# A change to a kernel

A Trainium2 kernel in Tile. Each change is traced through the code before it is run; then its result is given, and at the end why.

## The inputs

From the reference program:

~~~python
D_MODEL = 1024
BATCH = 1
SEQ = 256
DEPTH = 2
GRID_W = 64
CTX_LEN = 256
EPS = 1e-6
N_HEADS = 8
HEAD_DIM = 64
V_DIM = 2 * HEAD_DIM
QK_W = N_HEADS * 2 * HEAD_DIM
ATTN_W = N_HEADS * V_DIM
ROPE_HALF = HEAD_DIM // 2
ROPE_BASE = 10000.0
Q_BLOCK = 128
POOL_SIZES = (2, 4, 8, 16)
N_POOL_GROUPS = 4
POOL_W = D_MODEL
POOL_G = POOL_W // N_POOL_GROUPS
CONV_W = D_MODEL
CONV_K = 3
N_BRANCH = 3
N_MOD = 6
N_KEYS = 128
N_EXPERTS = N_KEYS * N_KEYS
PEER_HEADS = 8
PEER_TOPK = 16
PEER_QDIM = 256
PEER_HALF = PEER_QDIM // 2
PEER_CHUNK = 128
Q_OFF = 0
K_OFF = Q_OFF + QK_W
V_OFF = K_OFF + QK_W
POOL_OFF = V_OFF + ATTN_W
CIN_OFF = POOL_OFF + POOL_W
CB_OFF = CIN_OFF + CONV_W
CC_OFF = CB_OFF + CONV_W
GATE_OFF = CC_OFF + CONV_W
IN_W = GATE_OFF + N_BRANCH * D_MODEL
RET_HEADS = (3 * D_MODEL // 8) // HEAD_DIM
MOBA_HEADS = (3 * D_MODEL // 8) // HEAD_DIM
CONV_GROUPS = (D_MODEL // 4) // HEAD_DIM
RET_WIDTH = RET_HEADS * HEAD_DIM
MOBA_WIDTH = MOBA_HEADS * HEAD_DIM
def setup_inputs(seed=0):
    out = dict(first_inputs(seed))
    for name, value in second_inputs(seed + 1).items():
        if name != "x":
            out[name + "_2"] = value
    return out
def setup_inputs(seed=0):
    import zlib
    import numpy as np
    out = dict(_drawn_inputs(seed))
    spreads = {}
    factors = {'q_norm_g': 4.801,
     'k_norm_g': 4.751,
     'attn_norm_g': 3.327,
     'pool_scale': 2.853,
     'ffn1_norm_2': 4.408,
     'mix_norm_2': 2.769,
     'conv_b_2': 3.161,
     'conv_ln_g_2': 34.615,
     'conv_ln_b_2': 31.696,
     'ffn2_norm_2': 5.445,
     'final_norm_2': 7.434}
    for name, (base, spread) in spreads.items():
        noise = np.random.default_rng([zlib.crc32(name.encode()), seed]).standard_normal(out[name].shape)
        drawn = base * np.exp(spread * noise) if base else spread * noise
        out[name] = __import__('jax').numpy.asarray(drawn.astype(out[name].dtype))
    for name, factor in factors.items():
        out[name] = (out[name] * factor).astype(out[name].dtype)
    return out
~~~

## The kernel

This version passes the check below. Parts that the changes do not touch are left out, as marked.

~~~python
import math
from contextlib import ExitStack
import numpy as np
import concourse.bass as bass
import concourse.tile as tile
from concourse import mybir
from concourse._compat import with_exitstack
F32 = mybir.dt.float32
F32R = mybir.dt.float32r
F16 = mybir.dt.float16
I32 = mybir.dt.int32
U32 = mybir.dt.uint32
# ... lines 13 to 16 left out
NL = 2
# ... lines 18 to 32 left out
XA, XB = 6,1
GATES = (4, 5, 6, 7, 0, 1, 2, 3)
EARLY = 6
P2 = 1500
def mod_slots(ct, b):
    return (16 + (ct - 1) * 2 + b - 1,) if ct and b else ()
def gate_slots(k, b):
    i = 2 * k + b
    return (30, 31) if i == 0 else (31 + i,) if i < 9 else ()
LATE = [i for i in range(16, 118) if i % 2 or i % 20 == 0]
def mod_late(i):
    n = LATE.index(i)
    return (0, 40 + n) if n < 8 else (1, n - 8)
START = ([("mod", 0, u) for u in (0, 1, 2, 3, 8, 9, 10, 11, 4, 5)] + [("conv", 0, 0)] + [("mod", 0, u) for u in (6, 7)]
         + [("conv", 0, 1)] + [("mod", 0, u) for u in (12, 13, 14, 15)] + [("conv", 0, 2)])
def ffn_down(n):
    return [] if n in (0, NFF - 1) else [n - 1] if n < NFF else [NFF - 2, NFF - 1]
def plan():
    order = []
    def qkv(l, p):
        for u in range(2):
            order.append(("v", l, p * 2 + u))
        for u in range(4):
            order.append(("qk", l, p * 4 + u))
    order.extend(START)
    for l in range(NL):
        for ct in range(8):
            for b in range(3):
                if l or ct:
                    order.append(("conv", l, ct * 3 + b))
                if l == 0:
                    order.extend(("modt", 0, n) for n in mod_slots(ct, b))
        for k, n in enumerate(GATES):
            for b, u in enumerate((("gate", l, 16 + n), ("co", l, n))):
# ... lines 67 to 86 stand in the diff
            order.append(("wq", l, u))
        for i in range(128):
            order.append(("u", l, i))
            if l == 0 and i in LATE:
                order.append(("modt",) + mod_late(i))
        for i in range(128):
            order.append(("vv", l, i))
    for l in range(NL):
        def ffn(w):
            for n in range(NFF + 1):
                if n < NFF:
                    order.append(("f%dg" % w, l, n))
                    order.append(("f%du" % w, l, n))
                for u in ffn_down(n):
                    order.append(("f%dd" % w, l, u))
        ffn(1)
        for u in range(7):
            order.append(("t2", l, u))
        for u in range(24):
            order.append(("n2", l, u))
        for u in O2_ORDER:
# ... lines 108 to 113 stand in the diff
    def __init__(self, nc, pool, order, arrays, raw_bufs=5, hl_bufs=3, ahead=2):
        self.nc, self.pool, self.order, self.arrays = nc, pool, order, arrays
        self.rb, self.hb, self.ahead = raw_bufs, hl_bufs, ahead
        self.side = None
        self.more, self.limit = (None, 0), 0
        self.own = {}
        self.p = self.nd = self.ns = self.nh = 0
        self.raw, self.hi, self.hl = {}, {}, {}
        self.pool_every = 0
        self.pre = {}
    def _ap(self, i):
        k, l, u = self.order[i]
        a = self.arrays[k]
        return a[l, u]
    def extend(self, pool, bufs, upto):
        self.more, self.limit = (pool, bufs), self.order.index(upto)
    def early(self, pool, units):
        for key in units:
            i = self.order.index(key)
            assert i >= self.nd
            self.pre[i] = pool
    def early_load(self, key):
        i = self.order.index(key)
        raw = self.pre[i].tile([128, 1024], F32, name="er", bufs=1)
        a = self._ap(i)
        self.nc.sync.dma_start(raw[:, :a.shape[1]], a)
        self.pre[i] = (self.pre[i], raw, a.shape[1])
    def early_split(self, key):
        pool, raw, w = self.pre[self.order.index(key)]
        h = pool.tile([128, 1024], F32R, name="eh", bufs=EARLY)
        self.nc.scalar.activation(h[:, :w], raw[:, :w], AF.Copy)
        lo = pool.tile([128, 1024], F32R, name="el", bufs=EARLY)
        self.nc.vector.tensor_sub(lo[:, :w], raw[:, :w], h[:, :w].bitcast(F32))
        self.pre[self.order.index(key)] = (h, lo)
# ... lines 148 to 150 left out
        live = [x[2] for x in self.raw.values()]
        pool, bufs = self.more
# ... lines 153 to 157 left out
        t = (pool if extra else self.pool).tile([128, 1024], F32, name="raw", bufs=bufs if extra else self.rb)
        self.nc.sync.dma_start(t[:, :w], a)
        self.raw[i] = (t, w, extra)
# ... lines 161 to 172 left out
    def _low(self, i):
# ... lines 174 to 176 left out
        on_pool = self.pool_every and i % self.pool_every == 0
# ... lines 178 to 182 left out
    def _split(self, i):
        return self.order[i][0] != "modt" and i not in self.pre
    def pump(self, ahead=None):
        n = len(self.order)
        ahead = self.ahead if ahead is None else ahead
        while self.ns < n and sum(k >= self.p for k in self.hl) < ahead:
            self._loads()
            while self.nh < min(n, self.nd) and sum(k >= self.p for k in self.hi) < 2:
# ... lines 191 to 193 left out
            if self._split(self.ns):
                self._low(self.ns)
            self.ns += 1
        self._loads()
    def _loads(self):
        while self.nd < len(self.order) and self._load(self.nd):
            self.nd += 1
    def next(self, kind, l, u, ahead=None):
        assert self.order[self.p] == (kind, l, u), (self.order[self.p], (kind, l, u))
# ... lines 203 to 213 left out
class Side:
# ... lines 215 to 218 left out
        self.slot = [0.0] * 4
# ... lines 220 to 281 left out
    def tick(self, dt):
        self.now += dt
        while True:
            while any(x[0] <= self.now for x in self.lates):
# ... lines 286 to 304 left out
    def drain(self):
        while self.lanes or self.lates:
            self.step()
@with_exitstack
def tile_dit_peer_conformer(ctx: ExitStack, tc: tile.TileContext, A, out):
    nc = tc.nc
    consts = ctx.enter_context(tc.tile_pool(name="consts", bufs=1))
    strm = ctx.enter_context(tc.tile_pool(name="strm", bufs=2))
    psum = ctx.enter_context(tc.tile_pool(name="psum", bufs=4, space=bass.MemoryType.PSUM))
# ... lines 314 to 316 left out
        return psum.tile([128, 512], F32, name="pA", bufs=4)
# ... lines 318 to 320 left out
        return psum.tile([128, 512], F32, name="pB", bufs=4)
    W = Stream(nc, strm, plan(), A)
# ... lines 323 to 373 left out
    def mod_unit(l, c, u, bank):
# ... lines 375 to 377 left out
        h, lo = W.next("mod", l, c * 4 + u)
# ... lines 379 to 394 left out
    def mod_tile(l, n, S, junk):
        raw = W.next("modt", l, n)
# ... lines 397 to 426 left out
    def two_rows(pool, upd, halves, tiles, ss, bufs=2):
# ... lines 428 to 439 left out
    def norm_rows(pool, tiles, ss, bufs=2, act=True):
# ... lines 441 to 452 left out
        xfs, held = {}, {}
# ... lines 454 to 509 left out
    def tproj(key, X, T, bank=None, mid=None):
        h, lo = W.next(*key)
# ... lines 512 to 524 left out
    def ktile_acc(acc, kind, l, units, stat_of, first, last):
        for k, u in enumerate(units):
            end = last and k == len(units) - 1
            w = W.next(kind, l, u)
# ... lines 529 to 536 left out
    def mixer(l, kp, norm_ctx=None, convs=None):
        last = l == NL - 1
        lam_init = 0.8 - 0.6 * math.exp(-0.3 * l)
        T = 256 if last else 512
        nt = T // 128
        ns = T // 256
        with ExitStack() as st:
# ... lines 544 to 550 left out
            ups = [mp.tile([128, ns, 272], F32, name=f"upad{i}") for i in range(2)]
# ... lines 552 to 572 left out
            if l == 0:
                W.extend(phase.enter_context(tc.tile_pool(name="raw1", bufs=1)), XB, ("gate", 0, 16 + GATES[0]))
# ... lines 575 to 585 left out
            for ct in range(8):
# ... lines 587 to 594 left out
                nc.vector.tensor_mul(u[:, :, 8:264], ph[:, :T].rearrange("p (s t) -> p s t", t=256),
                                     cs.rearrange("p (s t) -> p s t", t=256))
                pb = proj(2)
                y = m1.tile([128, ns, 256], F32, name="tmpb", bufs=2)
                nc.vector.tensor_scalar(y, u[:, :, 7:263], pc(l, "cw", ct), None, op0=OP.mult)
                for k in (1, 2):
                    nc.vector.scalar_tensor_tensor(y, u[:, :, 7 + k:263 + k], pc(l, "cw", k * 8 + ct), y,
                                                   op0=OP.mult, op1=OP.add)
                yf = y.rearrange("p s t -> p (s t)")
                nc.vector.scalar_tensor_tensor(yf, yf, 0.5, pb[:, :T], op0=OP.mult, op1=OP.mult)
                split(CG[0][:, ct], CG[1][:, ct], yf)
                if l == 1 and ct < 2:
                    norm_ctx[ct]()
                if l == 1 and ct == 2:
                    W.pool_every = 0
                if l == 0 and ct == 0:
                    nc.scalar.activation(S, S, AF.Silu)
                    nc.gpsimd.dma_start(sb_d, S[0:1].rearrange("p s k -> p (s k)"))
            tables()
            def sig(pool, key, tag="sig"):
                p = tproj(key, X, T)
                g = pool.tile([128, T], F32, name=tag, bufs=2 if tag == "sig" else 4)
                nc.scalar.activation(g, p[:, :T], AF.Tanh, scale=0.5)
                use("a", T)
                return g
            for k, n in enumerate(GATES):
                g = sig(m1, ("gate", l, 16 + n))
                md(gate_slots(k, 0))
                pco = tproj(("co", l, n), CG, T)
                md(gate_slots(k, 1))
                nc.vector.scalar_tensor_tensor(merged[:, n], g, 1.0, pco[:, :T], op0=OP.add, op1=OP.mult)
# ... lines 626 to 632 stand in the diff
                def post_a(t):
                    busy.add(t)
                    n0 = 256 if (last and t >= 2) else 0
                    g0 = n0 // 64
                    ng = 8 - g0
                    q = qk[t]
                    s2 = m2.tile([128, 512], F32, name="qsq", bufs=1)
                    nc.scalar.activation(s2[:, n0:], q[:, n0:], AF.Square)
                    yield "a", 512
                    s8 = tiny.tile([128, 8], F32, name="s8", bufs=4)
                    nc.vector.tensor_reduce(s8[:, g0:], s2[:, n0:].rearrange("p (g d) -> p g d", d=64), axis=AX.X, op=OP.add)
                    nc.vector.tensor_scalar(s8[:, g0:], s8[:, g0:], 1.0 / 64, EPS, op0=OP.mult, op1=OP.add)
# ... lines 645 to 651 stand in the diff
                    q = qk[t]
                    q3 = q[:, n0:].rearrange("p (g d) -> p g d", d=64)
                    nc.vector.tensor_mul(q3, q3, R.pop(("p", t))[:, :, None].to_broadcast([128, ng, 64]))
                    k0 = n0 // 256
                    q4 = q[:, n0:].rearrange("p (q g d) -> p q g d", d=64, g=4)
                    if t < 2:
                        s2 = m2.tile([128, 512], F32, name="qsq", bufs=1)
                        b2 = s2.rearrange("p (q g d) -> p q g d", d=64, g=4)
                        for hf in range(2):
                            nc.vector.tensor_mul(b2[:, :, :, hf * 32:hf * 32 + 32], q4[:, :, :, 32 - hf * 32:64 - hf * 32],
# ... lines 662 to 671 stand in the diff
                    QT[hh] = [m2.tile([128, T], F32R, name="qt" + x, bufs=2) for x in "HL"]
                    KT[hh] = [m2.tile([128, 512], F32R, name="kt" + x, bufs=2) for x in "HL"]
                    bs = []
                    for c, n in ((cq, nt), (ck, 4)):
                        b = bankB()
                        for t in range(n):
                            nc.tensor.transpose(b[:, t * 128:(t + 1) * 128], qk[t][:, c], ident)
                        bs.append(b[:, :n * 128])
                    pre_done.add((p, hh))
                    yield "e", 0
                    for dst, b in zip((QT[hh], KT[hh]), bs):
                        yield from split2(*dst, b, 512)
                def scores(hh, s, qts):
                    k0 = 256 * s
                    nk = 512 - k0
                    nq = len(qts)
                    bs = [bankB() for _ in range(2)]
                    for n, qt in enumerate(qts):
                        q0 = s * 256 + qt * 128
                        for a_, b_, st, en in ((0, 0, True, False), (0, 1, False, False), (1, 0, False, True)):
                            for i in range(2):
                                r = slice(i * 64, i * 64 + 64)
                                nc.tensor.matmul(bs[i][:, n * nk:(n + 1) * nk], QT[hh][a_][r, q0:q0 + 128],
                                                 KT[hh][b_][r, k0:512], start=st, stop=en)
                    yield "e", 0
                    sm = tiny.tile([128, 4, 2, 2], F32, name="sm", bufs=4)
                    e = m2.tile([128, 2, 2, 256], F32, name="e", bufs=3)
                    ev = e.rearrange("p i a b -> p i (a b)")
# ... lines 700 to 706 stand in the diff
                            nc.scalar.activation(ev[:, i, c], bs[i][:, c], AF.Exp, bias=sm[:, 1, i, n:n + 1],
                                                 scale=0.125, accum_out=sm[:, 2, i, n:n + 1])
                    yield "a", 1400 * nq * nk // 512
                    nc.vector.reciprocal(sm[:, 3, :, :nq], sm[:, 2, :, :nq])
                    nc.vector.tensor_scalar(sm[:, 3, 1, :nq], sm[:, 3, 1, :nq], nlam, None, op0=OP.mult)
                    for n, qt in enumerate(qts):
                        c = slice(n * nk, (n + 1) * nk)
                        nc.vector.tensor_scalar(ev[:, 0, c], ev[:, 0, c], sm[:, 3, 0, n:n + 1], None, op0=OP.mult)
                        nc.vector.scalar_tensor_tensor(ev[:, 0, c], ev[:, 1, c], sm[:, 3, 1, n:n + 1], ev[:, 0, c],
                                                       op0=OP.mult, op1=OP.add)
                        E[hh, s, qt] = ev[:, 0, c]
                    yield "v", 1200 * nq * nk // 512 + 200
                def trans(hh, s):
                    nkt = 4 - 2 * s
                    AT[hh, s] = [m2.tile([128, nkt, 256], F32R, name=f"at{s}{x}") for x in "HL"]
                    bs = []
                    for k2 in range(nkt // 2):
                        b = bankB()
                        for j in range(2):
                            for qt in range(2):
                                kk = (k2 * 2 + j) * 128
                                nc.tensor.transpose(b[:, j * 256 + qt * 128:j * 256 + qt * 128 + 128],
                                                    E[hh, s, qt][:, kk:kk + 128], ident)
                        bs.append(b.rearrange("p (j q) -> p j q", j=2))
                    yield "e", 0
                    for k2, br in enumerate(bs):
                        yield from split2(*[x[:, k2 * 2:k2 * 2 + 2] for x in AT[hh, s]], br, 512)
                def outp(hh, s):
                    nkt = 4 - 2 * s
                    if hh not in OT:
                        OT[hh] = m2.tile([128, T], F32, name="ot", bufs=4)
                        SQ[hh] = m2.tile([128, T], F32, name="sq", bufs=1)
                    po = bankB()
                    for kt in range(nkt):
                        vt = s * 2 + kt
                        e0 = hh * 128
                        mm3(po[:, :256], (vh[:, vt, e0:e0 + 128], vl[:, vt, e0:e0 + 128]),
                            (AT[hh, s][0][:, kt], AT[hh, s][1][:, kt]), kt == 0, kt == nkt - 1)
                    c = slice(s * 256, s * 256 + 256)
                    yield "e", 0
                    nc.scalar.activation(SQ[hh][:, c], po[:, :256], AF.Square)
                    nc.scalar.activation(OT[hh][:, c], po[:, :256], AF.Copy)
                    yield "a", 600
                def sums(hh):
                    pr = bankB()
                    for t in range(nt):
                        nc.tensor.matmul(pr[:, t:t + 1], SQ[hh][:, t * 128:(t + 1) * 128], ones, start=True, stop=True)
                    yield "e", 0
                    r = R[hh] = tiny.tile([128, nt], F32, name=f"rs{nt}")
# ... lines 756 to 762 stand in the diff
                        nc.tensor.transpose(pb[:, t * 128:(t + 1) * 128], R[hh][:, t:t + 1].to_broadcast([128, 128]), ident)
                    an = OT[hh]
                    yield "e", 0
                    nc.vector.scalar_tensor_tensor(an, OT[hh], ang, pb[:, :T], op0=OP.mult, op1=OP.mult)
                    yield "v", T
                    attns[2 * p + hh] = an
                if not last:
                    steps = [(post_a, 0), (post_a, 1), (post_b, 0), (post_a, 2), (post_b, 1), (post_a, 3), (post_b, 2), (post_b, 3), (pre, 0), (scores, 0, 0, (0,)), (scores, 0, 1, (0, 1)), (scores, 0, 0, (1,)), (pre, 1), (trans, 0, 1),
                             (scores, 1, 0, (0,)), (trans, 0, 0), (outp, 0, 1), (scores, 1, 1, (0, 1)), (outp, 0, 0),
                             (scores, 1, 0, (1,)), (sums, 0), (trans, 1, 1), (cast, 0), (trans, 1, 0), (outp, 1, 1),
                             (outp, 1, 0), (sums, 1), (cast, 1)]
                else:
                    steps = [(post_a, 0), (post_a, 1), (post_b, 0), (post_a, 2), (post_b, 1), (post_a, 3), (post_b, 2), (post_b, 3), (pre, 0), (scores, 0, 0, (0,)), (pre, 1), (scores, 0, 0, (1,)), (scores, 1, 0, (0,)), (trans, 0, 0),
                             (scores, 1, 0, (1,)), (outp, 0, 0), (trans, 1, 0), (sums, 0), (outp, 1, 0), (cast, 0),
                             (sums, 1), (cast, 1)]
                at = {}
                def seen(k):
                    return lambda: k in emitted
                def after(*keys):
                    return lambda: max(at.get(k, INF) for k in keys)
                for f, *a in steps:
                    hh = a[0]
                    if f is post_a:
                        d = (0.0, lambda: not busy, 0, 0.0, 0.8, 0.0)
                    elif f is post_b:
                        d = (after((post_a, hh)), lambda: not busy, 0, 0.0, 0.8, 0.0)
                    elif f is pre:
                        d = (after(*((post_b, t) for t in range(4))), seen((p - 1, "s", hh)), 2, 0.0, 1.3, 213.0 * (nt + 4))
                    elif f is scores:
                        s_, nq = a[1], len(a[2])
                        d = (after((pre, hh)), lambda: live[0] < 3 and (p - 1, "s", 1) in emitted, 2, 0.0, 1.3,
                             6 * nq * (512 - 256 * s_) / 2.4)
# ... lines 795 to 800 left out
                    elif f is sums:
                        d = (after(*((outp, hh, z) for z in range(ns))), None, 1, 0.0, 0.6, 107.0 * nt)
                    else:
                        d = (after((sums, hh)), None, 1, 0.0, 1.0, 213.0 * nt)
# ... lines 805 to 821 left out
            emitted = {(-1, "s", 0), (-1, "s", 1), (-1, "o", 1), (-1, "c")}
            merged_ = set()
            live = [0]
            attns, pre_done = {}, set()
            def qkv(p):
                nv = 3 if last else 2
                while p >= nv and (p - nv, "o", 1) not in emitted:
                    side.step()
                vh = m2.tile([128, 4, 256], F32R, name="vh", bufs=nv)
                vl = m2.tile([128, 4, 256], F32R, name="vl", bufs=nv)
                bv = [bankA() for _ in range(2)]
                wv = [W.next("v", l, p * 2 + u, 1) for u in range(2)]
                for t in range(4):
                    c = slice(t * 128, t * 128 + 128)
                    for d in range(8):
                        j = (d % 4) * 256
                        mm3(bv[t // 2][:, t % 2 * 256:t % 2 * 256 + 256], (X[0][:, d, c], X[1][:, d, c]),
                            [x[:, j:j + 256] for x in wv[d // 4]], d == 0, d == 7)
                        tick(3 * 256 / 2.4)
                for i in range(2):
                    split(vh[:, 2 * i:2 * i + 2], vl[:, 2 * i:2 * i + 2], bv[i].rearrange("p (t e) -> p t e", t=2))
                    use("a", 512)
                    use("v", 512)
                bk = [bankA() for _ in range(4)]
                for u in range(4):
                    h, lo = W.next("qk", l, p * 4 + u)
                    for t in range(4):
                        n0 = 256 if (last and t >= 2) else 0
                        for j in range(2):
                            d = u * 2 + j
                            c = slice(t * 128, t * 128 + 128)
                            w0 = j * 512
# ... lines 854 to 860 stand in the diff
                    n0 = 256 if (last and t >= 2) else 0
                    q = m2.tile([128, 512], F32, name=f"qk{t}", bufs=2) if last else hres[t // 2][:, (t % 2) * 512:(t % 2) * 512 + 512]
                    if t % 2:
                        nc.vector.tensor_copy(q[:, n0:], bk[t][:, n0:])
                    else:
                        nc.scalar.activation(q[:, n0:], bk[t][:, n0:], AF.Copy)
                    use("v" if t % 2 else "a", 512 - n0)
                    qk.append(q)
                return qk, vh, vl
            def finish(g):
                while side.active(g):
                    side.step()
            def gates(n, tag="sig"):
                return [sig(m2, ("gate", l, n + j), tag) for j in range(2)]
            def merge(p, gs=None):
                gs = gs or gates(2 * p)
                finish(gens[p])
                for j in range(2):
                    n = 2 * p + j
                    g = gs[j]
                    nc.vector.scalar_tensor_tensor(g, g, 1.0, attns.pop(n), op0=OP.add, op1=OP.mult)
                    nc.gpsimd.tensor_add(merged[:, n], merged[:, n], g)
                    use("v", T)
                    use("p", T)
                merged_.add(p)
            def chain(n, PL):
                lo_w = (2, 4, 8, 16)[n] // 2
                hi_w = lo_w - 1
                for j in range(2):
                    u = ups[j]
                    yield (0.0, lambda: (n, j) in pooled, 0, 0.0, 0.0, 0.0)
                    c_, a0, a1 = u, 0, 272
                    for lev in range(n + 1):
                        nx = m2.tile([128, ns, 272], F32, name=f"ps{lev % 2}")
                        b0, b1 = (1, 0) if lev == 0 else (1 << (lev - 1), 1 << (lev - 1))
                        nc.gpsimd.tensor_add(nx[:, :, a0 + b0:a1 - b1], c_[:, :, a0:a1 - b0 - b1], c_[:, :, a0 + b0 + b1:a1])
                        a0, a1 = a0 + b0, a1 - b1
                        c_ = nx
                    m = m2.tile([128, ns, 272], F32, name=f"ps{(n + 1) % 2}")[:, :, 0:256]
                    yield (side.use("p", (n + 1) * 280 * ns), None, 0, 0.0, 0.0, 0.0)
                    nc.vector.scalar_tensor_tensor(m, c_[:, :, 8:264], 1.0 / (2 * lo_w), u[:, :, 8:264], op0=OP.mult, op1=OP.subtract)
                    for e0, ew, ic in ((0, lo_w, 0), (256 - hi_w, hi_w, 8)):
                        if ew == 0:
                            continue
                        ed = icnt[:, n * 16 + ic:n * 16 + ic + ew]
                        nc.gpsimd.tensor_mul(m[:, :, e0:e0 + ew], c_[:, :, 8 + e0:8 + e0 + ew], ed[:, None, :].to_broadcast([128, ns, ew]))
                        nc.gpsimd.tensor_sub(m[:, :, e0:e0 + ew], m[:, :, e0:e0 + ew], u[:, :, 8 + e0:8 + e0 + ew])
                    side.use("v", 256 * ns)
                    yield (side.use("p", 200), None, 0, 0.0, 0.0, 0.0)
                    plh, pll = [z[:, j].rearrange("p (s t) -> p s t", t=256) for z in PL]
                    nc.scalar.activation(plh, m, AF.Copy)
                    yield (side.use("a", T), None, 0, 0.0, 0.0, 0.0)
                    nc.vector.tensor_sub(pll, m, plh.bitcast(F32))
                    side.use("v", T)
            pooled = set()
            gens = []
            def start(p):
# ... lines 918 to 924 stand in the diff
                    use("a", T)
                    use("v", T)
            for n in range(4):
                PL = [m2.tile([128, 2, T], F32R, name="plH"), m2.tile([128, 2, T], F32R, name="plL")]
                for j in range(2):
                    ct = 2 * n + j
                    pp = tproj(("pool", l, ct), X, T)
                    u = ups[j]
                    nc.scalar.activation(u[:, :, 8:264], pp[:, :T].rearrange("p (s t) -> p s t", t=256), AF.Copy)
                    use("a", T)
                    pooled.add((n, j))
# ... lines 936 to 946 stand in the diff
                for g in gs:
                    nc.vector.tensor_scalar(g, g, 0.5, 0.5, op0=OP.mult, op1=OP.add)
                    use("v", T)
                finish(ch)
                h, lo = W.next("pw", l, n)
                for j in range(2):
                    pp = bankA()
                    for c in range(2):
                        o = c * 256 + j * 128
                        mm3(pp[:, :T], (h[:, o:o + 128], lo[:, o:o + 128]), (PL[0][:, c], PL[1][:, c]), c == 0, c == 1)
                    tick(6 * T / 2.4)
                    tm = gs[j]
                    nc.vector.scalar_tensor_tensor(tm, pp[:, :T], pc(l, "psc", 2 * n + j), gs[j], op0=OP.mult, op1=OP.mult)
# ... lines 960 to 967 stand in the diff
                    d = u * 2 + j
                    ts = slice(t * 128, t * 128 + 128)
                    mm3(bk[t], (X[0][:, d, ts], X[1][:, d, ts]),
                        [x[:, j * 512:(j + 1) * 512] for x in w], d == 0, d == 7)
                    tick(3 * 512 / 2.4)
            bks = []
            for c in range(2 if last else 1):
                bks.append([bankA() for _ in range(nt)])
                for u in range(3):
                    w = W.next("wo", l, c * 4 + u)
                    for t in range(nt):
                        wo_mm(t, u, w, c, bks[c])
            merge(3, g3)
            side.drain()
            cur["side"] = W.side = None
            W.pool_every = 0
            phase.close()
            keys = kp.enter_context(tc.tile_pool(name=f"keys{l}", bufs=1, side="right")).tile([128, 16, 128], F32, name="keys")
            m3 = phase.enter_context(tc.tile_pool(name=f"mixc{l}", bufs=1))
            hs = list(hres)
            if not last:
                W.own[W.order.index(("wq", l, 0))] = (m3, 1)
                for i in range(2):
                    nc.sync.dma_start(hres[i], A["x"][i * 128:(i + 1) * 128, :])
                for i in range(2):
                    t = m3.tile([128, D], F32, name=f"hcw{i}")
                    nc.scalar.dma_start(t, A["ctx"][i * 128:(i + 1) * 128, :])
                    hs.append(t)
            for n in (6, 7):
                split(X[0][:, n, :T], X[1][:, n, :T], merged[:, n])
            rows = [gate_row(m3, l, 2, s) for s in range(ns)]
            for i in range(0, 16, 4):
                nc.scalar.dma_start(keys[:, i:i + 4].rearrange("p a b -> p (a b)"), A["keys"][l][:, i * 128:(i + 4) * 128])
            ss = [new_ss() for _ in range(ns)]
            def upd(t, c):
                h_update(m3, ss[t // 2], t, bks[c][t], slice(c * 512, c * 512 + 512), c, rows[t // 2], hs[t])
            if last:
                held = [W.next("wo", l, c * 4 + 3, 1) for c in range(2)]
                for t in range(nt):
                    for c in range(2):
                        wo_mm(t, 3, held[c], c, bks[c])
            else:
                w = W.next("wo", l, 3)
                for t in range(nt):
                    wo_mm(t, 3, w, 0, bks[0])
                for t in range(nt):
                    upd(t, 0)
                bks.append([bankA() for _ in range(nt)])
                held = {}
                for u in range(4):
                    held[u] = W.next("wo", l, 4 + u)
                    for t in range(nt if u < 2 else 0):
                        wo_mm(t, u, held[u], 1, bks[1])
                def last_mm(t=nt - 1):
                    for u in (2, 3):
                        wo_mm(t, u, held[u], 1, bks[1])
                for t in range(nt - 1):
                    last_mm(t)
            early = []
            def fill(u, s):
                if u == s == 0:
                    for i in range(2):
                        nc.scalar.dma_start(hc_d[i], hs[2 + i])
                if s == 0:
                    early.append((bankA(), W.next("wq", l, u, 2 - u)))
                wq_mm(*early[u], slice(s * 256, s * 256 + 256))
            seg_tail(m3, ns, upd, (0, 1) if last else (1,), hs, ss, mod_ab(l, "n2g", 3), "AABBBBAA" if last else "BBBB",
                     *((None, None) if last else (fill, last_mm)))
            phase.close()
            return keys, early
    def wq_mm(p, w, cs):
        for d in range(8):
            mm3(p[:, cs], [x[:, d * 128:(d + 1) * 128] for x in w], [x[:, d, cs] for x in X], d == 0, d == 7)
            tick(3 * 256 / 2.4)
    def seg_tail(pool, ns, upd, halves, hs, ss, ab, banks, fill=None, then=None):
        xs = two_rows(pool, upd, halves, hs[0:2], ss[0], 2 if fill is None else 4)
        def rest(*ts):
            for t in ts:
                for dh in halves:
# ... lines 1047 to 1053 stand in the diff
        rest(2)
        norm_cols(pool, xs, ab[0], 0, 3, banks, then)
        rest(3)
        xs = norm_rows(pool, hs[2:4], ss[1], 4)
        for k in range(2):
            fill(k, 0)
        norm_cols(pool, xs, ab[1], 256)
        for k in range(2):
            fill(k, 1)
    iota16 = consts.tile([128, 16], F32, name="iota16")
    nc.gpsimd.iota(iota16, pattern=[[1, 16]], base=0, channel_multiplier=0, allow_small_or_imprecise_dtypes=True)
    def peer(l, hcp, kp, keys, early):
        last = l == NL - 1
        T = 256 if last else 512
        nt = T // 128
        ns = T // 256
        TB = 32
        ntb = T // TB
        CI = 2048 // T
        gel_d = [dram.tile([128, CI, T], F32, name=f"gel{l}_{c}") for c in range(128 // CI)]
        g_d = dram.tile([ntb, 128, 128, TB], F32, name=f"gmat{l}")
        hs = list(hres)
        later = None
        with ExitStack() as st:
            pp = st.enter_context(tc.tile_pool(name=f"peer{l}", bufs=1))
            IT = pp.tile([128, 2, T], F16, name="IT")
            GT = pp.tile([128, 2, T], F16, name="GT")
            GN = pp.tile([128, nt, 128], F32, name="GN")
            IN = pp.tile([128, nt, 2, 128], F32, name="IN")
            iota = pp.tile([128, 128, 2], F16, name="iota")
            nc.gpsimd.iota(iota, pattern=[[1, 128], [0, 2]], base=0, channel_multiplier=0, allow_small_or_imprecise_dtypes=True)
            iotac = pp.tile([128, 128], F16, name="iotac")
# ... lines 1086 to 1096 left out
            sv = tk.tile([128, nt, 16, 16], F32, name="sv")
            si = tk.tile([128, nt, 16, 16], U32, name="si")
            qs = {}
            def topk_keys():
                for c in range(16):
                    while c not in qs or (c < 2 and c + 1 not in qs):
# ... lines 1103 to 1105 left out
                    for t in range(nt):
# ... lines 1107 to 1109 left out
                    for t in range(nt):
# ... lines 1111 to 1124 left out
            side = cur["side"] = W.side = Side(24 * T / 2.4 / (nt + 1.3), ring)
            side.add(select())
            W.pool_every = 1
# ... lines 1128 to 1132 left out
            def route():
                for t in range(nt):
# ... lines 1135 to 1169 left out
                sm = tk.tile([128, nt, 8], F32, name="smx")
                for t in range(nt):
# ... lines 1172 to 1174 left out
                for t in range(nt):
# ... lines 1176 to 1180 left out
                for i in range(3):
                    b = bankB()
                    for t in range(nt):
# ... lines 1184 to 1192 left out
                W.pool_every = 0
# ... lines 1194 to 1215 left out
                for q in range(0, T // 4, 2):
# ... lines 1217 to 1229 left out
                    pend.extend((q + j, Am[:, 4 * j:4 * j + 4], Bm[:, :, 2 * j:2 * j + 2]) for j in range(2))
# ... lines 1231 to 1236 left out
            nsteps = nt * (2 + TKW * 13.2) + 4 + T // 4 + 2 + (13 + AY if l == 0 else 0)
            side.period = 112 * 24 * T / 2.4 / nsteps
            W.pool_every = PE_R
# ... lines 1240 to 1261 left out
            GB = 2 if not last else 4
            for i in range(128):
# ... lines 1264 to 1268 left out
                h, lo = W.next("u", l, i)
# ... lines 1270 to 1285 left out
                if i == 118:
                    side.drain()
                    cur["side"] = W.side = None
# ... lines 1289 to 1294 left out
                if i == 122:
                    rows = [gate_row(vp, l, 5, s) for s in range(ns)]
                if i == 125:
                    wmul(0)
            acc = [[None, None] for _ in range(nt)]
            for t in range(nt):
# ... lines 1301 to 1303 left out
            if not last:
# ... lines 1305 to 1316 left out
            for i in range(128):
# ... lines 1318 to 1324 left out
                hl = W.next("vv", l, i, 1 if i >= 126 else None)
# ... lines 1326 to 1329 left out
                for t in range(nt):
                    vmm(t, i, w, hl)
            def last_mm(t=nt - 1):
# ... lines 1333 to 1335 left out
            for t in range(nt if last else nt - 1):
                last_mm(t)
            ss = [new_ss() for _ in range(ns)]
# ... lines 1339 to 1341 left out
            ab = mod_ab(l + 1, "n1g", 0) if not last else [(pc(0, "f1g"), None)]
            seg_tail(vp, ns, upd, (0, 1), hs, ss, ab, "AABBBBAA" if last else "AAAA", None, None if last else last_mm)
        if not last:
# ... lines 1345 to 1348 left out
            def ctx_cols():
                with tc.tile_pool(name="nctx", bufs=1) as np_:
# ... lines 1351 to 1373 left out
    def ffn(l, w, g, early=()):
        with ExitStack() as st:
# ... lines 1376 to 1379 left out
            for n in range(NFF + 1):
# ... lines 1381 to 1393 left out
                if k >= 0 and k % 2 == 0 and k // 2 < len(early):
                    W.early_load(early[k // 2])
                if k > 0 and k % 2 and k // 2 < len(early):
                    W.early_split(early[k // 2])
# ... lines 1398 to 1452 left out
    def mixer2(l, b2, g, ep):
        dec, msk, blk2, blk64, VP = b2
        with ExitStack() as st:
# ... lines 1456 to 1460 left out
            side = cur["side"] = W.side = Side(P2, ring)
# ... lines 1462 to 1674 left out
            for c in range(6):
                kind, w = "mr"[c // 3], c % 3
                bk = [bankA() for _ in range(2)]
                for u in range(4):
                    h, lo = W.next("n2", l, c * 4 + u)
# ... lines 1680 to 1728 left out
            for n, kt in enumerate(O2_ORDER):
                while kt not in done:
# ... lines 1731 to 1734 left out
            cur["side"] = W.side = None
# ... lines 1736 to 1738 left out
        with tc.tile_pool(name=f"m2t{l}", bufs=1) as tp:
            seg2_tail(tp, upd, g, "AABBBBAA")
    with tc.tile_pool(name="nrm0", bufs=1) as np_, tc.tile_pool(name="raw0", bufs=1) as rp:
        W.extend(rp, XA, ("conv", 0, 3))
        W.own = {W.order.index(("conv", 0, b)): (rp, 3) for b in range(3)}
# ... lines 1744 to 1746 left out
        W.pump()
# ... lines 1748 to 1754 left out
        def rows_of(s):
            xs.extend(norm_rows(np_, hs[2 * s:2 * s + 2], sx[s], 4, False))
# ... lines 1757 to 1777 left out
        convs, held = [], []
        def half(b, k):
            if k == 0:
                held.append(W.next("conv", 0, b))
# ... lines 1782 to 1790 left out
        after = {("mod", 0): [(stats, 0)], ("mod", 1): [(stats, 1)], ("mod", 2): [(rows_of, 0), (stats, 2)], ("mod", 3): [(stats, 3)],
                 ("mod", 8): [(finish,)], ("mod", 9): [(rows_of, 1)], ("mod", 10): [(flip, 0, bankA), (flip, 1, bankA)],
                 ("mod", 11): [(flip, 2, bankA), (flip, 3, bankA), (finish,), (scale_cols, 0), (place, 0), (place, 1), (parts, 0)],
                 ("mod", 4): [(place, 2), (parts, 1)], ("mod", 5): [(place, 3), (parts, 2), (parts, 3)],
                 ("mod", 12): [(finish,)], ("mod", 15): [(flip, 4, bankA), (flip, 5, bankB)],
                 ("conv", 2): [(finish,), (scale_cols, 1), (place, 4), (place, 5), (flip, 6, bankB), (parts, 4), (place, 6), (flip, 7, bankB),
# ... lines 1797 to 1808 left out
        W.pool_every = 0
# ... lines 1810 to 1814 left out
    with tc.tile_pool(name="hcp", bufs=1) as hcp:
# ... lines 1816 to 1819 left out
    with tc.tile_pool(name="b2", bufs=1) as b2p:
# ... lines 1821 to 1837 left out
        for l in range(NL):
            ep = ExitStack()
            early = [("t2", l, u) for u in range(EARLY)]
            W.early(ep.enter_context(tc.tile_pool(name=f"early{l}", bufs=1, side="right")), early)
# ... lines 1842 to 1859 left out
def layout(inp):
# ... lines 1861 to 1885 left out
    a["gate"] = tr(w[:, :, 7168:10240])
# ... lines 1887 to 1950 left out
def build(nc, arrays):
    A = {}
    for n, v in arrays.items():
        A[n] = nc.dram_tensor("in_" + n, v.shape, mybir.dt.from_np(v.dtype), kind="ExternalInput").ap()
# ... lines 1955 to 1966 left out
~~~

## The check

Each version is built for the chip and then run in the instruction-level simulator with its race detector on. The run must end, and the outputs must be finite and agree with the reference within bounds. A version can fail by a data race, a semaphore race, a deadlock, NaN or inf, wrong values, a read of memory that it has not written, or a refusal by the build. The simulator fills memory that was never written with NaN and refuses most reads of bytes that still belong to an earlier tile. Tile gives a tile its slot at its first write; tiles of one tag take their slots in the order in which the code first writes them, while other ready work may be reordered; a deadlock over slots is found when the kernel is built. The race detector takes semaphore waits and drains, with what follows from them, as order. Queue order serves between TensorE's matmuls and transposes, except in the row-tile case below; on another engine it does not order a compute instruction's write after an earlier compute instruction's read, whatever the distance. It also counts as data races, when nothing orders them, two engines on one PSUM bank and 32-partition quadrant, reads included; two matmuls from different row tiles of one tiling mode into one bank and quadrant; and two Pool instructions in which different Q7 cores both read or both write the same 16 partitions, the cores being counted from each operand's start partition. A wait on an engine's compute instruction covers its earlier compute instructions. Most reads of SBUF or PSUM bytes last written under another tensor's name are refused, padding included.

## Change 1, to the kernel above

~~~diff
--- before.py
+++ after.py
@@ -67,20 +67,23 @@
                 order.append(u)
                 if l == 0:
                     order.extend(("modt", 0, m) for m in gate_slots(k, b))
-        qkv(l, 0)
+        lead = LEAD[l]
+        for p in range(lead):
+            qkv(l, p)
         for p in range(4):
             for j in range(2):
                 order.append(("pool", l, 2 * p + j))
-            if p < 3:
-                qkv(l, p + 1)
-            if p == 3:
-                order.extend(("gate", l, 4 + j) for j in range(2))
+            merges = MERGES[l][p]
+            order.extend(("gate", l, 2 * m + j) for m in merges[0] for j in range(2))
+            if p + lead < 4:
+                qkv(l, p + lead)
+            order.extend(("gate", l, 2 * m + j) for m in merges[1] for j in range(2))
             order.extend(("gate", l, 8 + 2 * p + j) for j in range(2))
+            order.extend(("gate", l, 2 * m + j) for m in merges[2] for j in range(2))
             if p == 3:
                 order.extend(("gate", l, 6 + j) for j in range(2))
             order.append(("pw", l, p))
-            if 0 < p < 3:
-                order.extend(("gate", l, 2 * p - 2 + j) for j in range(2))
+            order.extend(("gate", l, 2 * m + j) for m in merges[3] for j in range(2))
         for u in WO_ORDER[l]:
             order.append(("wo", l, u))
         for u in range(16):
@@ -108,6 +111,10 @@
             order.append(("o2", l, u))
         ffn(2)
     return order
+LEAD = (1, 2)
+NO = ((), (), (), ())
+MERGES = ((NO, NO, ((0,), (), (), ()), ((1,), (), (2,), ())),
+          (NO, ((), (), (), (0,)), ((), (), (), (1,)), ((), (2,), (), ())))
 WO_ORDER = ((0, 1, 2, 3, 4, 5, 6, 7), (0, 1, 2, 4, 5, 6, 3, 7))
 O2_ORDER = (3, 4, 6, 7, 5, 0, 1, 2)
 class Stream:
@@ -626,7 +633,7 @@
             phase.close()
             m2 = phase.enter_context(tc.tile_pool(name=f"mixb{l}", bufs=1))
             side = cur["side"] = W.side = Side(2000 if not last else 1400, ring)
-            W.pool_every = 3
+            W.pool_every = 0 if last else 3
             def attn(p, qk, vh, vl):
                 QT, KT, E, AT, OT, SQ, R = {}, {}, {}, {}, {}, {}, {}
                 busy = set()
@@ -645,7 +652,7 @@
                     busy.discard(t)
                     yield "v", 600
                     R["p", t] = root(s8[:, g0:], ng)
-                    yield "p", 100
+                    yield "p", 80 * ng
                 def post_b(t):
                     n0 = 256 if (last and t >= 2) else 0
                     ng = 8 - n0 // 64
@@ -662,10 +669,10 @@
                                                  RS[:, t, :, None, hf * 32:hf * 32 + 32].to_broadcast([128, 2, 4, 32]))
                         nc.vector.tensor_mul(q4, q4, RC[:, t, :, None, :].to_broadcast([128, 2, 4, 64]))
                         nc.vector.tensor_add(q, q, s2)
-                        yield "v", 2200
+                        yield "v", 2500
                     else:
                         nc.vector.tensor_mul(q4, q4, g2[:, k0:, None, :].to_broadcast([128, 2 - k0, 4, 64]))
-                        yield "v", 1000 - 500 * k0
+                        yield "v", 1150 - 575 * k0
                 def pre(hh):
                     cq = slice(hh * 128, hh * 128 + 128)
                     ck = slice(256 + hh * 128, 256 + hh * 128 + 128)
@@ -700,7 +707,7 @@
                     for i in range(2):
                         nc.vector.tensor_reduce(sm[:, 0, i, :nq], bs[i].rearrange("p (n k) -> p n k", k=nk), axis=AX.X, op=OP.max)
                     nc.vector.tensor_scalar(sm[:, 1, :, :nq], sm[:, 0, :, :nq], -0.125, None, op0=OP.mult)
-                    yield "v", 1100 * nq * nk // 512 + 100
+                    yield "v", 1250 * nq * nk // 512 + 100
                     for i in range(2):
                         for n in range(nq):
                             c = slice(n * nk, (n + 1) * nk)
@@ -756,7 +763,7 @@
                     nc.vector.tensor_scalar(r, pr[:, :nt], 1.0 / 128, EPS, op0=OP.mult, op1=OP.add)
                     yield "v", 50
                     root(r, nt)
-                    yield "p", 100
+                    yield "p", 100 + 80 * nt
                 def cast(hh):
                     pb = bankB()
                     for t in range(nt):
@@ -854,7 +861,7 @@
                             mm3(bk[t][:, n0:512], (X[0][:, d, c], X[1][:, d, c]),
                                 (h[:, w0 + n0:w0 + 512], lo[:, w0 + n0:w0 + 512]), d == 0, d == 7)
                         tick(6 * (512 - n0) / 2.4)
-                while p and (p - 1, 1) not in pre_done:
+                while p and (p - 1 - last, 1) not in pre_done and p > last:
                     side.step()
                 qk = []
                 for t in range(4):
@@ -918,7 +925,8 @@
                 g = attn(p, *qkv(p))
                 gens.append(g)
                 side.add(g)
-            start(0)
+            for p in range(LEAD[l]):
+                start(p)
             def merged_split(a, b):
                 for k in range(a, b):
                     split(X[0][:, k, :T], X[1][:, k, :T], merged[:, k])
@@ -936,11 +944,15 @@
                     if j == 0:
                         ch = chain(n, PL)
                         side.add(ch)
-                if n < 3:
-                    start(n + 1)
-                if n == 3:
-                    merge(2)
+                for m in MERGES[l][n][0]:
+                    merge(m)
+                if n + LEAD[l] < 4:
+                    start(n + LEAD[l])
+                for m in MERGES[l][n][1]:
+                    merge(m)
                 gs = gates(8 + 2 * n)
+                for m in MERGES[l][n][2]:
+                    merge(m)
                 if n == 3:
                     g3 = gates(6, "ot")
                     merged_split(0, 3)
@@ -960,8 +972,8 @@
                     nc.gpsimd.tensor_add(merged[:, 2 * n + j], merged[:, 2 * n + j], tm)
                     use("v", T)
                     use("p", T)
-                if 0 < n < 3:
-                    merge(n - 1)
+                for m in MERGES[l][n][3]:
+                    merge(m)
             merged_split(3, 6)
             def wo_mm(t, u, w, c, bk):
                 for j in range(2):
@@ -1047,7 +1059,7 @@
                     upd(t, dh)
         if fill is None:
             norm_cols(pool, xs, ab[0], 0, 2 if ns == 2 else 3, banks, then)
-            W.pool_every = 0 if ns == 1 else 2
+            W.pool_every = 0
             W.pump(3)
             rest(*range(2, 2 * ns))
             return
~~~

### Trace

1. The diff, hunk by hunk.
 - `plan()`: `qkv` units move ahead by `LEAD[l]`, and merge gate units are placed by `MERGES[l][p]`.
 - `LEAD`, `NO`, `MERGES`: new module constants.
 - `W.pool_every = 0 if last else 3`: which engine does some low-part splits in layer 1.
 - Yield costs in `post_a`, `post_b`, `scores`, `sums`: numbers for the `Side` time model only.
 - `qkv`: the wait on `pre_done` becomes `(p - 1 - last, 1)` with `p > last`; it guards tags `qk0..qk3` (layer 1) and `hres` (layer 0).
 - `start`: looped `LEAD[l]` times.
 - The pool loop: `merge(m)` at four places; tags `sig` (2 buffers), `ot` (4), PSUM `pA` (4).
 - `seg_tail`: `W.pool_every = 0`.

2. Does the stream order still match the calls? `next` asserts it.
 - Layer 0, lead 1: qkv 0; p=0: pool 0,1, qkv 1, gates 8,9, pw 0; p=1: pool 2,3, qkv 2, gates 10,11, pw 1; p=2: pool 4,5, gates 0,1, qkv 3, gates 12,13, pw 2; p=3: pool 6,7, gates 2,3, gates 14,15, gates 4,5, gates 6,7, pw 3.
 - The code runs two `tproj("pool")`, `MERGES[0]`, `start(n + LEAD)`, `MERGES[1]`, `gates(8 + 2 * n)`, `MERGES[2]`, `g3`, `pw`, `MERGES[3]`. These are the same places.
 - Layer 1, lead 2: qkv 0,1; p=0 brings qkv 2, p=1 brings qkv 3 and gates 0,1 after pw 1; p=2 brings gates 2,3 after pw 2; p=3 brings gates 4,5 before gates 14,15. This matches too.
 - Each of merges 0, 1, 2 occurs once per layer, and `merge(3, g3)` follows. The constants stand after `def plan()` but are looked up when it is called. The order holds.

3. Can layer 1 overwrite `qk` data? `name=f"qk{t}", bufs=2` when `last`. p=0 takes slot 0 and p=1 slot 1 with no wait. p=2 waits for `(0, 1)` in `pre_done`, added after the last transposes that read the `qk` of p=0. p=3 waits for `(1, 1)`. In layer 0, `p - 1 - 0` and `p > 0` give the old wait, and `hres` has one copy. Every reader of the old slot is therefore emitted before the new write.

4. `vh`, `vl`: layer 1 has three buffers; p=0,1,2 fill them, and p=3 waits for `(0, "o", 1)`. Does that step depend on a later merge? Attentions 0 and 1 need two `ot` tiles each, four in all, so attention 0 reaches its output step with no merge. The exact gates of `trans` and `outp` are left out; the printed `(p - 1, "s", hh)` only looks back to an earlier p. No circular wait appears here.

5. Layer 1 now lets `post_a`/`post_b` of two attentions interleave, and `busy = set()` is per attention. `qsq` has one buffer. Suppose attention 1 writes `qsq` and yields, and attention 0 then enters `post_b` and writes its own `qsq`. The second write waits for attention 1's `tensor_reduce`, which is emitted later. If that reduce may go first, no cycle closes here.

6. Could `s8` close that cycle? Its tag has four buffers. `root(r, nt)` discards its result in `sums`, which suggests that `root` works in place, so an `s8` may live until `post_b` pops it. The step order a0, a1, b0, a2, b1, a3 keeps about two alive per attention. Attention 2 starts copying only after `(0, 1)` is in `pre_done`, so at most two attentions are in their post steps: four tiles, four buffers. `post_b` reads R in its first multiply, before it needs `qsq`, so an `s8` is freed without a `qsq` slot. For reduces to be emitted against the order of their Squares, the later "a" completion would have to come first; the `Side` body is left out, but `yield "a", 512` adds the same cost for each.

7. Layer 0, n=3, is the tight place. `gs = gates(14)` takes both `sig` slots; then `merge(2)` calls `gates(4)`, asking for two more `sig` tiles while `gs` is still to be read by the `pw` product. Is this a deadlock? The banks of gates 4 and 5 (two of four `pA`, taking `tproj` to default to `bankA`) wait for `sig`. `g3` takes the other two banks and writes tag `ot`. `pw` then needs a `pA` bank, and its result frees `gs`.

8. That closes if at least one `g3` tile gets an `ot` slot without `merge(2)`. `merge(0)` and `merge(1)` have freed four tiles; attention 2 uses two; two slots remain for attention 3 and `g3`. The cycle needs attention 3 to have emitted `outp` for both heads before `g3`.

9. Estimate: after `start(3)` come about ten projections, each 24 × 512 / 2.4 = 5120 ns, plus a `pw` product of about 2.6 µs: some 54 µs. At a side period of 2000 that is about 27 steps. At `start(3)`, `(2, 1)` was in `pre_done`, so attention 2 is past step 13 of 28 and about 15 remain. About 12 are left for attention 3, less what the chains take. Its head 1 `outp` is step 25. So `g3[0]` probably finds a slot: its bank is released, `pw` j=0 runs, `gs[0]` is freed, gate 4's Tanh runs, and the rest unwinds. `finish(gens[2])` may add steps; the picking rule is left out, so a small risk stays.

10. Does `merged_split(0, 3)` after `merge(2)` spoil operands? It writes X tiles 0..2 after the projections of gates 4 to 7, the last X readers in the loop, are emitted; `pw` reads PL. `merged` 4 and 5 are split later by `merged_split(3, 6)`, after `merge(2)`. Values stay in order.

11. `pool_every = 0` sends no low-part subtraction to GpSimd: the guard `self.pool_every and ...` avoids a modulo by zero, and the choice of engine changes no operand memory. The yield costs, `80 * ng` among them, change only emission times. Nothing grows in SBUF: no tile or buffer count is added.

12. Weighing. Everything is under Tile's own dependency tracking, so unordered accesses are not expected, and the arithmetic is the same in another order. The riskiest new access is `merge(2)` asking for `sig` slots while `gs` holds both; it is closed by `g3` taking a free `ot` slot, which lets `pw` run and free `gs`. That rests on an estimate of the side schedule, so a slot deadlock is the chief alternative. The forecast is a pass.

Verdict before the run: it passes the check (chance of passing: 70 in 100).

### Result

The version deadlocked.

~~~text
DeadlockException: Deadlock detected!
Tile sig_5003 (needed by I-5004, InstActivation from kernel.py::624) is waiting for a slot of tag 'sig' (without tag= or offset=, a tile's tag is its name) of pool 'mixb0' (bufs=2); all of that tag's slots are held by sig_4859, sig_4928.
Tile raw_5097 (needed by I-5098, InstDMACopy from kernel.py::166) is waiting for a slot of tag 'raw' (without tag= or offset=, a tile's tag is its name) of pool 'strm' (bufs=5); all of that tag's slots are held by raw_4727, raw_4810, raw_4865, raw_4934, raw_5009.
Tile pB_5065 (needed by I-5066, InstMatmult from kernel.py::366) is waiting for a slot of tag 'pB' (without tag= or offset=, a tile's tag is its name) of pool 'psum' (bufs=4); all of that tag's slots are held by pB_4978, pB_5020, pB_5043, pB_5044.
If the tiles on a line above must be live at the same time, raise bufs= for their tag or give some of them another tag.
  line 1976, in kernel: build(nc, arrays)
  line 1969, in build: with tile.TileContext(nc) as tc:
~~~

## Trying a fix

Step 7 names the cycle. In `mixb0`, `sig_5003` is gate 4's Tanh output; `sig_4859` and `sig_4928` are `gs`, held for the `pw` product. `raw_5097` and `pB_5065` are further waits. `merge(2)` must precede `gs`, as layer 1 already has it.

~~~diff
--- before.py
+++ after.py
@@ -114,5 +114,5 @@
 LEAD = (1, 2)
 NO = ((), (), (), ())
-MERGES = ((NO, NO, ((0,), (), (), ()), ((1,), (), (2,), ())),
+MERGES = ((NO, NO, ((0,), (), (), ()), ((1,), (2,), (), ())),
           (NO, ((), (), (), (0,)), ((), (), (), (1,)), ((), (2,), (), ())))
 WO_ORDER = ((0, 1, 2, 3, 4, 5, 6, 7), (0, 1, 2, 4, 5, 6, 3, 7))
~~~

`plan()` and the loop read the same table, so the stream order follows. Gates 4 and 5 are now consumed before `gs` takes `sig`, and attention 2 releases its `ot` tiles before `g3` asks for two. No buffer is added. `finish(gens[2])` now comes earlier and may emit more side steps at once. The remaining risk is a second slot cycle, likely in layer 1, where the attentions share four `ot` tiles; a pass is more likely. Chance of passing: 80 in 100.

The patched version passed the check.

The run confirms that moving `merge(2)` ahead of `gs` removes the deadlock; the patched version was not run on a chip. It cures the fault and adds no order beyond the kernel's old one. It gives up the change's later place for layer 0's `merge(2)`; the rest stays. "`merge(2)` must precede `gs`" is too strong: more `sig` buffers might also serve, untested. The pass does not prove which tile `sig_5003` was.

## Why change 1 failed

The rule, from the code and the message: the work that releases at least one of the first two tiles of a two-buffer tag must not depend, directly or through another shared resource, on a third tile having its slot. In the failing order, the last reads of `gs` stand in and after the product with `pp[:, :T]`, which are written after `merge(2)`.

Before the change, `if n == 3: merge(2)` stood ahead of `gs`, so gates 4 and 5 had been read in `merge` before the next two `sig` tiles were needed.

On a chip. The build stops while the instructions are being ordered, so no program exists and nothing reaches a chip.

The trace in hindsight. Step 7 found the exact place and asked the right question. Step 8 closed it too soon: "That closes if at least one `g3` tile gets an `ot` slot". Beyond the `pA` banks that step 7 counted, it weighed only `ot`, a tag that is not in the message.

`g3` and `pw` also need streamed weights, which pass through `raw` (five buffers) and the splits, and side steps need `pB`. The message lists the waits but not every link between them, and much of the stream's buffer code is left out. `merge(2)` moreover runs `finish(gens[2])`, which can emit more side steps before `g3`. Step 9 mentions that only as a small risk; neither the weight stream nor `pB` was followed. Its arithmetic estimates only `ot` and so cannot close the question; its conclusion that "the rest unwinds" was false.

The printed code was enough for the warning: two `sig` tiles held until after `pw`, two more requested before it, and the removed lines placing `merge(2)` ahead of `gs`. Step 12 named this as the riskiest access, yet rested the pass on the estimate. The patched version needs no such estimate for `sig`.

To carry over. When a change moves a call that takes tiles of a tag, count the tiles of that tag still awaiting a later read at the new place. If they and the tiles that the call needs live at once exceed `bufs`, an escape must be followed through every shared resource of the releasing work, weight stream and PSUM banks included.
